# A change to a kernel

A Trainium2 kernel in raw Bass. Each change is traced through the code before it is run; then its result is given, and at the end why.

## The inputs

From the reference program:

~~~python
D_MODEL = 1024
BATCH = 1
SEQ = 1024
DEPTH = 1
DN_HEAD_DIM = 64
DN_WIDTH = D_MODEL // 4
DN_HEADS = DN_WIDTH // DN_HEAD_DIM
DN_CONV = 4
DN_CHUNK = 64
AT_HEAD_DIM = 64
AT_WIDTH = D_MODEL // 2
AT_HEADS = AT_WIDTH // AT_HEAD_DIM
WINDOWS = ((128, 1), (512, 4), (2048, 16))
AT_BLOCK = 128
N_BUCKETS = 32
MAX_DISTANCE = 2048
CV_WIDTH = D_MODEL // 4
CV_KERNEL = 31
MIX_WIDTH = DN_WIDTH + AT_WIDTH + CV_WIDTH
N_IN = 4 * DN_WIDTH + 2 * DN_HEADS + 3 * AT_WIDTH + 2 * CV_WIDTH
N_GROUPS = 4
EXPERTS_PER_GROUP = 8
N_EXPERTS = N_GROUPS * EXPERTS_PER_GROUP
TOP_K = 2
D_EXPERT = D_MODEL // 2
MOE_BLOCK = 128
NEG_INF = -1e30
EPS = 1e-6
kernel_name = 'hymba_style_deltanet_dilated_conformer_hmoe'
_drawn_inputs = setup_inputs
def setup_inputs(seed: int = 0) -> dict:
    key = jax.random.key(seed)
    ks = jax.random.split(key, 24)
    L = DEPTH
    def nrm(k, shape, scale):
        return jax.random.normal(k, shape, jnp.float32) * scale
    dt = jnp.exp(jax.random.uniform(ks[5], (L, DN_HEADS), minval=math.log(1e-3), maxval=math.log(1e-1)))
    return {
        'x': nrm(ks[0], (BATCH, SEQ, D_MODEL), 1.0),
        'norm_mix': 1.0 + nrm(ks[1], (L, D_MODEL), 0.02),
        'w_in': nrm(ks[2], (L, D_MODEL, N_IN), D_MODEL ** -0.5),
        'dn_conv': nrm(ks[3], (L, DN_CONV, 3 * DN_WIDTH), DN_CONV ** -0.5),
        'dn_a_log': jnp.log(jax.random.uniform(ks[4], (L, DN_HEADS), minval=1.0, maxval=16.0)),
        'dn_dt_bias': dt + jnp.log(-jnp.expm1(-dt)),
        'dn_out_norm': 1.0 + nrm(ks[6], (L, DN_HEAD_DIM), 0.02),
        'at_q_norm': 1.0 + nrm(ks[7], (L, AT_HEAD_DIM), 0.02),
        'at_k_norm': 1.0 + nrm(ks[8], (L, AT_HEAD_DIM), 0.02),
        'rel_bias': nrm(ks[9], (N_BUCKETS, AT_HEADS), 0.5),
        'cv_dw': nrm(ks[10], (L, CV_KERNEL, CV_WIDTH), CV_KERNEL ** -0.5),
        'cv_dw_bias': nrm(ks[11], (L, CV_WIDTH), 0.02),
        'cv_ln_g': 1.0 + nrm(ks[12], (L, CV_WIDTH), 0.02),
        'cv_ln_b': nrm(ks[13], (L, CV_WIDTH), 0.02),
        'w_out': nrm(ks[14], (L, MIX_WIDTH, D_MODEL), MIX_WIDTH ** -0.5),
        'norm_ffn': 1.0 + nrm(ks[15], (L, D_MODEL), 0.02),
        'router_group_w': nrm(ks[16], (L, D_MODEL, N_GROUPS), D_MODEL ** -0.5),
        'router_group_b': nrm(ks[17], (L, N_GROUPS), 0.01),
        'router_expert_w': nrm(ks[18], (L, D_MODEL, N_EXPERTS), D_MODEL ** -0.5),
        'router_expert_b': nrm(ks[19], (L, N_EXPERTS), 0.01),
        'ex_gate': nrm(ks[20], (L, N_EXPERTS, D_MODEL, D_EXPERT), D_MODEL ** -0.5),
        'ex_up': nrm(ks[21], (L, N_EXPERTS, D_MODEL, D_EXPERT), D_MODEL ** -0.5),
        'ex_down': nrm(ks[22], (L, N_EXPERTS, D_EXPERT, D_MODEL), D_EXPERT ** -0.5),
    }
def setup_inputs(seed=0):
    import zlib
    import numpy as np
    out = dict(_drawn_inputs(seed))
    spreads = {}
    factors = {'dn_out_norm': 12.251,
     'at_q_norm': 8.0,
     'at_k_norm': 6.009,
     'cv_ln_g': 11.572,
     'cv_ln_b': 4.465,
     'router_group_b': 17.519,
     'router_expert_b': 12.344,
     'norm_ffn': 3.178}
    for name, (base, spread) in spreads.items():
        noise = np.random.default_rng([zlib.crc32(name.encode()), seed]).standard_normal(out[name].shape)
        drawn = base * np.exp(spread * noise) if base else spread * noise
        out[name] = jnp.asarray(drawn.astype(out[name].dtype))
    for name, factor in factors.items():
        out[name] = (out[name] * factor).astype(out[name].dtype)
    return out
~~~

## The kernel

This version passes the check below. Parts that the changes do not touch are left out, as marked.

~~~python
import math
from contextlib import ExitStack
import numpy as np
import concourse.bass as bass
from concourse import mybir
F32 = mybir.dt.float32
U32 = mybir.dt.uint32
ALU = mybir.AluOpType
ACT = mybir.ActivationFunctionType
AX = mybir.AxisListType
P = 128
SEQ = 1024
# ... lines 13 to 28 left out
EXPERTS = GROUPS * PER_GROUP
# ... lines 30 to 32 left out
C_ID, C_TRI, C_ONE, C_NEG, C_BD = 0, P, 2 * P, 3 * P, 4 * P
C_IOTA = C_BD + P
C_E = C_IOTA + P
C_J = C_E + EXPERTS
C_TOK = C_J + 8
C_HALF = C_TOK + TILES
C_J128 = C_HALF + 8
# ... lines 40 to 54 stand in the diff
        elif kind == "T":
            passes.append(("three", (next(ranks["three"]), 0), (next(ranks["one"]), 0)))
        elif kind == "P":
            passes.append(("halves", (next(ranks["two"]), 0), (next(ranks["two"]), 0)))
        elif whole == 0:
            passes.append(("three", (0, 1), (next(ranks["one"]), 0)))
        elif whole == 1:
            passes.append(("halves", (1, 1), (next(ranks["two"]), 0)))
        else:
            passes.append(("three", (next(ranks["three"]), 0), (whole, 1)))
    return passes
PASSES = expert_passes()
NP = len(PASSES)
EXTRA = 20
SLOTS = NP + EXTRA
BLOCKS = {"whole": ((0, 128, 0),), "halves": ((0, 64, 0), (64, 128, 1)),
          "three": ((0, 32, 0), (32, 64, 0), (64, 96, 0), (96, 128, 1))}
OF_KIND = {kind: [n for n in range(NP) if PASSES[n][0] == kind] for kind in BLOCKS}
BY_KIND = OF_KIND["whole"] + OF_KIND["three"] + OF_KIND["halves"]
COLUMN = [BY_KIND.index(n) for n in range(NP)]
N_WHOLE, N_THREE = len(OF_KIND["whole"]), len(OF_KIND["three"])
# ... lines 76 to 78 left out
N_BUFFERS = 9
def weight_plan():
    products = []
    for n in range(NP):
        products += [("gate", n), ("up", n)] + ([("down", n - 1)] if n else [])
    products.append(("down", NP - 1))
    first, last = {}, {}
    for at, (part, n) in enumerate(products):
        for s in experts_of(n):
# ... lines 88 to 94 stand in the diff
        loads.append((part, s, b, uses[b], products[at] if at >= 0 else None))
        free.append((last[part, s], b))
    return loads
WEIGHT_LOADS = weight_plan()
BUFFER = {(part, s): b for part, s, b, _, _ in WEIGHT_LOADS}
LANDED = {(part, s): 16 * use for part, s, _, use, _ in WEIGHT_LOADS}
M_KEY, M_EYE, M_PLACE = 0, EXPERTS, 2 * EXPERTS
NMOE = M_PLACE + RANKED
# ... lines 103 to 117 left out
def shape_constants():
    j, i = np.arange(P)[:, None], np.arange(P)[None, :]
    cols = [(i == j), (j <= i), np.ones((P, P)), np.where(j <= i, 0.0, NEG)]
    cols.append(i // HD == j // HD)
    cols.append(np.broadcast_to(i, (P, P)))
    cols.append(np.broadcast_to(np.arange(EXPERTS), (P, EXPERTS)))
    cols.append(np.broadcast_to(np.arange(8), (P, 8)))
    cols.append(np.arange(P)[:, None] + P * np.arange(TILES)[None, :])
    cols.append(np.full((P, 8), -0.5))
    cols.append(np.broadcast_to(P * np.arange(8), (P, 8)))
    cols.append(np.broadcast_to(np.where(np.arange(8), P * np.arange(8), 1e9), (P, 8)))
    cols.append(np.broadcast_to(np.tile(np.arange(EXPERTS), 8), (P, 256)))
    return np.ascontiguousarray(np.concatenate([np.asarray(c, np.float32) for c in cols], 1))
def order_constants():
    part, e = np.arange(P)[:, None], np.arange(EXPERTS)[None, :]
    mine, block = part % EXPERTS, part // EXPERTS
    sides = ([(s, 0) for s in range(EXPERTS)] + [PASSES[n][1] for n in BY_KIND] + [PASSES[n][2] for n in BY_KIND[N_WHOLE:]])
# ... lines 135 to 142 stand in the diff
    rel = SEQ - 1 - np.arange(NREL)
    exact = N_BUCKETS // 2
    d = np.maximum(rel, 1).astype(np.float32)
    log_bucket = exact + (np.log(d / np.float32(exact)) / np.float32(math.log(MAX_DISTANCE / exact))
# ... lines 147 to 153 left out
def projection_steps():
    steps = [(0, "gate", c, n) for c in (0, 1) for n in (0, 1)]
# ... lines 156 to 163 left out
STEPS = projection_steps()
# ... lines 165 to 182 left out
def mixer_schedule():
    attention = []
    for m in range(N_STEPS + 1):
        if m + 1 < N_STEPS:
            attention.append((("scores", m + 1, 0), 0.45))
        if m:
            attention.append((("values", m - 1), 0.3 * (attention_step(m - 1)[1] + 1) + 0.5))
            if m % 4 == 0:
                attention.append((("att", m // 4 - 1), 0))
        attention.append(("slot", 0))
        if m < N_STEPS:
            attention.append((("turn", m), 0.3 * (attention_step(m)[1] + 1) + 0.5))
            if m % 4 == 3:
                attention.append((("rz", m // 4), 0))
        if m + 1 < N_STEPS and len(score_chunks(m + 1)) > 1:
            attention.append((("scores", m + 1, 1), 0.45))
        if m < N_STEPS and m % 4 == 3:
            attention.append((("zt", m // 4), 0.5))
        attention.append(("slot", 0))
    pieces = []
    phases = (TILES + 1) * DN_LAG
    for phase in range(phases):
        i, k = divmod(phase, DN_LAG)
        at = phase / phases
        if i:
            pieces.append((("dn", i - 1, k + DN_LAG), at))
        if i < TILES:
            pieces.append((("dn", i, k), at + 0.5 / phases))
    first = [("scores", 0, c) for c in range(len(score_chunks(0)))]
    out = []
    for t in range(TILES):
        out.append(("v", t))
        if t >= TILES - 1 - len(first) and first:
            out.append(first.pop(0))
    out += first
    total, done = 0.97 * sum(c for _, c in attention), 0
# ... lines 219 to 229 left out
def build(nc, a, out, debug_stop=None):
    ctx = ExitStack()
    with ctx:
        def sem(name):
            return ctx.enter_context(nc.semaphore(name))
        arena = ctx.enter_context(nc.sbuf_tensor("arena", [P, 53200], F32))
        ps = ctx.enter_context(nc.psum_tensor("ps", [P, 8, 512], F32))
        def cut(at, *dims):
            size = int(np.prod(dims))
            flat = arena[:, at:at + size]
            if len(dims) == 1:
                return flat
            names = "abcd"[:len(dims)]
            return flat.rearrange("p (%s) -> p %s" % (" ".join(names), " ".join(names)),
                                  **{n: d for n, d in zip(names[1:], dims[1:])})
        A, B, C, DV, E, F, G, H, I, J = 0, 8192, 16512, 24704, 28800, 34964, 41108, 43220, 45328, 47376
# ... lines 246 to 257 left out
        cst = cut(J, NCONST)
# ... lines 259 to 302 left out
        assert K + 3840 <= 53200
# ... lines 304 to 306 left out
        w_out = [cut(at, D) for at in (C, C + SEQ, C + 2 * SEQ, C + 4 * SEQ, C + 5 * SEQ, C + 6 * SEQ, B, B + D)]
        xs = cut(A, 2, D)
        g_ffn = cut(B + 2048, D)
        router = cut(B + 3072, KC, 8 + EXPERTS)
        logits = cut(B + 3400, TILES, 8 + EXPERTS)
# ... lines 312 to 316 left out
        gtop_i = cut(r0 + 128, TILES, 8).bitcast(U32)
        em = cut(r0 + 192, TILES, EXPERTS)
        etop = cut(r0 + 448, TILES, 8)
        etop_i = cut(r0 + 512, TILES, 8).bitcast(U32)
# ... lines 321 to 332 left out
        before = cut(r0 + 1664, TILES, EXPERTS)
        rtmp = cut(r0 + 2176, 2, 2, EXPERTS)
        e_count = cut(r0 + 2432, EXPERTS)
# ... lines 336 to 346 left out
        tok_of = cut(r1 + 864, SLOTS).bitcast(U32)
        dst_of = cut(r1 + 928, SLOTS).bitcast(U32)
        ov_e_f = cut(r1 + 784, EXTRA)
        ov_e = cut(r1 + 804, EXTRA).bitcast(U32)
        n_ov = cut(r1 + 824, 8).bitcast(U32)
        gates = cut(r1 + 840, 2, TILES)
        tok_b = cut(r1 + 856, 2).bitcast(U32)
        dst_t = cut(r1 + 862, 2)
        row_b = cut(r1 + 858, 2).bitcast(U32)
        gate_b = cut(r1 + 1006, 2).bitcast(U32)
        moe_at = A + 7168
        moe_c = cut(moe_at, NMOE)
        assert NMOE <= 144 and RANKED <= 72
        codeT = cut(moe_at + 144, P)
        perm = cut(moe_at + 272, RANKED)
        key_row = cut(moe_at + 344, EXPERTS)
        key_tmp = cut(moe_at + 376, EXPERTS)
        key_col = cut(moe_at + 408, 1)
        rank_col = cut(moe_at + 409, 1)
        rank_diag = cut(moe_at + 410, EXPERTS)
        rank_row = cut(moe_at + 442, EXPERTS)
        covered = cut(moe_at + 474, EXPERTS)
        covered_p = cut(moe_at + 506, EXPERTS)
        expert_of = cut(moe_at + 538, EXPERTS).bitcast(U32)
        row_gate = cut(moe_at + 570, NP + 2)
        left_code = cut(moe_at + 600, 256)
# ... lines 373 to 379 stand in the diff
        weights_at = (E, E + WSIZE, C, C + WSIZE, E + 2 * WSIZE, C + 2 * WSIZE, B + WSIZE, B, A)
        w_in_buf = [cut(at, KC, DE) for at in weights_at]
        w_down_buf = [cut(at, FC, D) for at in weights_at]
        hg = cut(G, 2, D)
# ... lines 384 to 390 left out
        ident = cst[:, C_ID:C_ID + P]
        tri = cst[:, C_TRI:C_TRI + P]
        ones = cst[:, C_ONE:C_ONE + P]
        negm = cst[:, C_NEG:C_NEG + P]
        bd = cst[:, C_BD:C_BD + P]
        half_neg = cst[:, C_HALF:C_HALF + 8]
# ... lines 397 to 503 left out
        rank_mm = sem("rank_mm")
        hots_done = sem("hots_done")
        list_v = sem("list_v")
        list_mm = sem("list_mm")
        slots_ready = sem("slots_ready")
        sides_ready = sem("sides_ready")
# ... lines 510 to 515 stand in the diff
        experts_known = sem("experts_known")
        weights_in = [sem(f"weights_in{n}") for n in range(N_BUFFERS)]
        extra_in = [sem(f"extra_in{n}") for n in range(2)]
        extra_down_in = [sem(f"extra_down_in{n}") for n in range(2)]
# ... lines 520 to 546 left out
        def sides_of(n):
            return {"whole": ((0, 128),), "three": ((0, 96), (96, 128)), "halves": ((0, 64), (64, 128))}[PASSES[n][0]]
        def landed_from(u, last):
            return 16 * sum(len(sides_of(n)) for n in range(last + 1) if n % 2 == u)
        def extras_loop(eng, body, before_them=None):
            more = eng.value_load(n_ov[0:1, 0:1], min_val=0, max_val=EXTRA)
# ... lines 553 to 559 left out
        def act_taken(step):
            glu = [n for n, s in enumerate(STEPS[:step + 1]) if s[1] == "glu"]
            return (dve_took, len(glu)) if STEPS[step][1] == "glu" else (act_took, step + 1 - len(glu))
        group_end = {g: max(n for n, s in enumerate(STEPS) if s[0] == g) + 1 for g in range(6)}
# ... lines 564 to 580 left out
        for ev in SCHEDULE:
            if ev[0] == "turn":
                TURNS += [("p", ev[1], g, c) for g, c in turn_groups(ev[1])]
            elif ev[0] == "zt":
                TURNS.append(("z", ev[1], 0, 4))
        TAKER = ["v" if (n % 2 and TURNS[n][0] == "p") else "a" for n in range(len(TURNS))]
        def taken(idx):
            who = TAKER[idx]
            return (s_turned_a if who == "a" else s_turned_v), TAKER[:idx + 1].count(who)
        first_turn = {}
        last_turn = {}
        for n, (kind, m, g, c) in enumerate(TURNS):
# ... lines 593 to 601 left out
        def _(sp):
            sp.dma_start(cst, a["constants"]).then_inc(consts_in, 16)
            for t in range(TILES):
                sp.dma_start(x_all[:, t, :], a["x"][t * P:(t + 1) * P, :]).then_inc(x_in[t], 16)
            for g, (c0, width) in enumerate(WGROUPS):
# ... lines 607 to 659 left out
            sp.dma_start(moe_c, a["order"]).then_inc(order_in, 16)
            sp.wait_ge(s_turned_a, TAKER.count("a"))
            sp.wait_ge(s_turned_v, TAKER.count("v"))
# ... lines 663 to 666 left out
            sp.wait_ge(d_dve, len(DVE_ORDER))
            sp.wait_ge(d_pe, len(PE_ORDER))
            used = {"gate": gate_mm, "up": up_mm, "down": down_mm}
            def load_weights(part, buf, expert, landed):
# ... lines 671 to 677 stand in the diff
                sp.dma_start(h2_dram[t * P:(t + 1) * P, :], h2s[:, t % 2, :]).then_inc(h2_out[t % 2], 16)
                if t + 2 < TILES:
                    sp.wait_ge(x2_out[t % 2], 16 * (t // 2 + 1))
                    sp.wait_ge(x2_sq, t + 1)
# ... lines 682 to 692 stand in the diff
                        sp.wait_ge(x2_out[u], 16 * TILES // 2)
                    sp.wait_ge(x2_sq, TILES)
                    sp.wait_ge(route_v, 1)
                elif weights_at[b] == A:
                    sp.wait_ge(gates_done, 1)
                expert = sp.value_load(expert_of[0:1, s:s + 1], min_val=0, max_val=EXPERTS - 1)
                load_weights(part, b, expert, weights_in[b])
            sp.wait_ge(extras_ready, 1)
            sp.wait_ge(down_mm, NP)
            def extra_weights(slot, u, pair):
                expert = sp.value_load(ov_e[0:1, bass.ds(2 * pair + u, 1)], min_val=0, max_val=EXPERTS - 1)
                sp.wait_ge(up_mm, slot - 1)
                load_weights("gate", u, expert, extra_in[u])
                load_weights("up", 2 + u, expert, extra_in[u])
                sp.wait_ge(down_mm, slot - 1)
                load_weights("down", 4 + u, expert, extra_down_in[u])
# ... lines 709 to 711 left out
        def _(pe):
            mm, tr = nc.tensor.matmul, nc.tensor.transpose
            pe.wait_ge(consts_in, 16)
            for t in range(TILES):
# ... lines 716 to 718 left out
                for half in range(2):
                    for c in range(4):
                        k = 4 * half + c
                        last = tr(ps[:, 2 * (t % 2) + half, c * P:(c + 1) * P], x_all[:, t, k * P:(k + 1) * P], ident)
# ... lines 723 to 725 left out
            for c in range(3):
                last = mm(ps[0:AT_HEADS, 5 + c, 0:384], par[0:N_BUCKETS + 1, P_RB:P_RB + AT_HEADS],
# ... lines 728 to 730 left out
            def turn_qk(j):
# ... lines 732 to 734 left out
                for c in range(4):
                    last = tr(ps[:, 4 + j % 2, c * P:(c + 1) * P], stage[:, j % 2, c * P:(c + 1) * P], ident)
                last.then_inc(qk_turned, 1)
            def sums_of_squares():
                pe.wait_ge(gate_v, 2)
                pe.wait_ge(cv_varsb, 1)
                mm(ps[:, 6, 0:32], tri, g_col, start=True, stop=True)
                mm(ps[:, 6, 32:64], ones, g_col, start=True, stop=True)
                pe.wait_ge(dn_squared, 4)
                heads = bd[:, 0:P:HD]
                for t in range(TILES):
                    for c in range(4):
                        at = 64 + (c // 2) * 32 + 4 * t + 2 * (c % 2)
                        last = mm(ps[:, 6, at:at + 2], dn_sq[:, c, t * P:(t + 1) * P], heads, start=True, stop=True)
                last.then_inc(sums_mm, 1)
            def chunk_decay(t):
# ... lines 751 to 755 left out
                for h in range(4):
                    mm(ps[:, 7, h * P:(h + 1) * P], g_col[:, 4 * t + h:4 * t + h + 1].to_broadcast([P, P]), tri,
                       start=True, stop=True)
                for c in range(4):
                    last = tr(ps[:, 6, c * P:(c + 1) * P], dconv[:, 2 + c, t * P:(t + 1) * P], ident)
                last.then_inc(chunk_pe, 1)
            def chunk_gram(t):
                pe.wait_ge(chunk_v, 2 * t + 1)
                for h in range(4):
                    rows = slice(HD * (h % 2), HD * (h % 2) + HD)
                    k_t = dconv[rows, 2 + h // 2, t * P:(t + 1) * P]
                    last = mm(ps[:, 6 + h % 2, (h // 2) * P:(h // 2 + 1) * P], k_t, k_t, start=True, stop=True)
                last.then_inc(chunk_pe, 1)
            def project(n):
                g, kind, c, m = STEPS[n]
# ... lines 771 to 894 left out
            for ev in SCHEDULE:
# ... lines 896 to 899 left out
                elif ev[0] == "scores":
# ... lines 901 to 907 left out
                    for hh in range(2):
                        rows = slice(HD * hh, HD * hh + HD)
                        last = mm(ps[:, 6 + hh, 0:w], qkT[rows, 0, pair, i * P:(i + 1) * P],
# ... lines 911 to 914 left out
                elif ev[0] == "turn":
# ... lines 916 to 918 left out
                    for g, cnt in turn_groups(m):
                        if idx >= 2:
                            pe.wait_ge(*taken(idx - 2))
                        for c in range(cnt):
# ... lines 923 to 925 left out
                            last = tr(ps[:, TB + idx % 2, c * P:(c + 1) * P], prob[m % 2][:, hh, b * P:(b + 1) * P], ident)
                        last.then_inc(s_turn, 1)
                        idx += 1
                elif ev[0] == "values":
# ... lines 930 to 937 left out
                    for b in range(i + 1):
                        for hh in range(2):
                            j = hh * (i + 1) + b
                            last = mm(ps[HD * hh:HD * hh + HD, PV, i % 4 * P:(i % 4 + 1) * P],
# ... lines 942 to 944 left out
                elif ev[0] == "zt":
# ... lines 946 to 948 left out
                    for c in range(4):
                        last = tr(ps[:, TB + idx % 2, c * P:(c + 1) * P], rzx[:, c * P:(c + 1) * P], ident)
# ... lines 951 to 956 left out
            def out_rows(t, half):
                if t >= 2 and half == 0:
                    pe.wait_ge(x2_done, t - 1)
                for k in range(KC):
                    last = mm(ps[:, 2 * (t % 2) + half, :], mixT(k, t),
# ... lines 962 to 964 left out
            def turn_x2(t):
# ... lines 966 to 968 left out
                for k in range(KC):
                    last = tr(ps[:, 4 + k // 4, (k % 4) * P:(k % 4 + 1) * P], xs[:, t % 2, k * P:(k + 1) * P], ident)
                last.then_inc(h2_turned, 1)
            def logits_of(t):
# ... lines 973 to 979 left out
                for k in range(KC):
                    last = mm(ps[:, 6, 0:8 + EXPERTS], h2T[:, t % 2, k, :], router[:, k, :], start=(k == 0), stop=(k == KC - 1))
                last.then_inc(logit_mm, 1)
            def ranks_of(t, at=64):
                pe.wait_ge(hots_done, t + 1)
                if t:
                    pe.wait_ge(rank_sb, min(t, TILES - 2))
                mm(ps[:, 6, at:at + 32], tri, hots[:, t, :], start=True, stop=False)
                last = mm(ps[:, 6, at:at + 32], ones, before[:, t, :], start=False, stop=True)
                if t == TILES - 1:
                    mm(ps[:, 6, 128:160], ones, hots[:, t, :], start=True, stop=False)
                    last = mm(ps[:, 6, 128:160], ones, before[:, t, :], start=False, stop=True)
                last.then_inc(rank_mm, 1)
            def list_of(t):
                for m in (2 * t, 2 * t + 1):
                    pe.wait_ge(list_v, m + 1)
                    mm(ps[:, 7, 0:256], r_hot[:, m % 2, :], r_val[:, m % 2, :], start=(m == 0), stop=(m == 2 * TILES - 1))\
                        .then_inc(list_mm, 1)
            def experts_by_rank():
                pe.wait_ge(order_done, 1)
                mm(ps[:, 4, 0:EXPERTS], cst[0:EXPERTS, C_TOK:C_TOK + 1].to_broadcast([EXPERTS, P]), perm[0:EXPERTS, 0:EXPERTS],
                   start=True, stop=True)
                mm(ps[:, 4, 40:40 + EXPERTS], ones[0:EXPERTS, :], rank_diag[0:EXPERTS, :], start=True, stop=True)\
                    .then_inc(order_mm, 1)
            def rows_by_rank():
                pe.wait_ge(codeT_done, 1)
                tr(ps[0:2 * EXPERTS, 5, 128:256], code[:, 0:2 * EXPERTS], ident).then_inc(list_mm, 1)
                pe.wait_ge(codeT_done, 2)
                both = slice(0, 2 * EXPERTS)
                mm(ps[:, 5, 0:NP], codeT[both, :], perm[both, EXPERTS:EXPERTS + NP], start=True, stop=True)
                right = EXPERTS + NP
                mm(ps[96:P, 5, N_WHOLE:N_WHOLE + N_THREE], codeT[both, 0:32], perm[both, right:right + N_THREE],
                   start=True, stop=True)
                mm(ps[64:P, 5, N_WHOLE + N_THREE:NP], codeT[both, 0:64], perm[both, right + N_THREE:RANKED],
# ... lines 1014 to 1018 left out
            for t in range(TILES):
                out_rows(t, 0)
                if t:
# ... lines 1022 to 1027 stand in the diff
                if t >= 2:
                    list_of(t - 2)
            turn_x2(TILES - 1)
            logits_of(TILES - 1)
# ... lines 1032 to 1038 left out
            def turn_rows(slot, u, landed):
# ... lines 1040 to 1042 left out
                for k in range(KC):
                    last = tr(ps[:, k // 4, (k % 4) * P:(k % 4 + 1) * P], hg[:, u, :].rearrange("p (c k) -> p k c", k=KC)[:, k, :], ident)
                last.then_inc(rows_turned, 1)
            def turn_act(slot):
                pe.wait_ge(act_done, slot + 1)
                at_least(pe, actT_done, slot)
                for k in range(FC):
                    last = tr(ps[:, 4, k * P:(k + 1) * P], act_g.rearrange("p (c k) -> p k c", k=FC)[:, k, :], ident)
                last.then_inc(act_turned, 1)
            def times_weights(to, rowsT, n_k, weights, blocks, cols):
                for k in range(n_k):
                    for r0, r1, buf in blocks:
                        last = mm(ps[r0:r1, to, :], rowsT[:, k, r0:r1], weights[buf][:, k, cols],
                                  start=(k == 0), stop=(k == n_k - 1))
                return last
            def landed_for(part, n):
                for s in experts_of(n):
                    pe.wait_ge(weights_in[BUFFER[part, s]], LANDED[part, s])
                return [(r0, r1, BUFFER[part, PASSES[n][1 + side][0]]) for r0, r1, side in BLOCKS[PASSES[n][0]]]
            def gate_up(n):
# ... lines 1063 to 1065 left out
                blocks = landed_for("gate", n)
                times_weights(2, hgT[:, n % 2], KC, w_in_buf, blocks, slice(0, DE)).then_inc(gate_mm, 1)
                at_least(pe, act_done, n)
                blocks = landed_for("up", n)
                times_weights(3, hgT[:, n % 2], KC, w_in_buf, blocks, slice(0, DE)).then_inc(up_mm, 1)
            def down(n):
                pe.wait_ge(actT_done, n + 1)
                at_least(pe, y_v, n)
                blocks = landed_for("down", n)
# ... lines 1075 to 1082 stand in the diff
                if n + 1 < NP:
                    turn_rows(n + 1, (n + 1) % 2, 16 * ((n + 1) // 2 + 1))
                if n:
                    down(n - 1)
                turn_act(n)
            down(NP - 1)
# ... lines 1089 to 1107 left out
        def _(v):
            tt, ts, stt = nc.vector.tensor_tensor, nc.vector.tensor_scalar, nc.vector.scalar_tensor_tensor
# ... lines 1110 to 1121 left out
            for n, (g, kind, c, m) in enumerate(STEPS):
                if kind == "glu":
# ... lines 1124 to 1128 left out
            for c in range(2):
                ts(yc[:, c, :], ypad[:, c, 0:SEQ], par[:, P_CVW + c * CV_TAPS:P_CVW + c * CV_TAPS + 1],
                   par[:, P_CVB + c:P_CVB + c + 1], ALU.mult, ALU.add).then_inc(tap_done, 1)
            for tap in range(1, CV_TAPS):
                for c in range(2):
                    v.wait_ge(tap_done, 2 * tap + c - 1)
                    col = P_CVW + c * CV_TAPS + tap
                    stt(yc[:, c, :], ypad[:, c, tap:tap + SEQ], par[:, col:col + 1], yc[:, c, :],
                        ALU.mult, ALU.add).then_inc(tap_done, 1)
            v.wait_ge(cv_mean, 1)
            for half in range(2):
                for c in range(2):
                    seg = yc[:, c, half * 512:(half + 1) * 512]
                    last = stt(seg, ps[:, 6 + half, :], -1.0 / CV_W, seg, ALU.mult, ALU.add)
            last.then_inc(cv_centred, 1)
            def dn_conv(c):
# ... lines 1145 to 1147 left out
                ts(dconv[:, c, :], dpad[:, c, 0:SEQ], par[:, w0:w0 + 1], None, ALU.mult)
                for tap in range(1, DN_TAPS):
                    nc.vector.drain()
                    last = stt(dconv[:, c, :], dpad[:, c, tap:tap + SEQ], par[:, w0 + tap:w0 + tap + 1], dconv[:, c, :],
# ... lines 1152 to 1198 left out
            for j in range(16):
# ... lines 1200 to 1226 left out
                if j < 8:
                    ts(ss2[:, j % 2, :], ss2[:, j % 2, :], HD * EPS, None, ALU.add).then_inc(qk_ss, 1)
                else:
                    ts(ss2[:, j % 2, :], ss2[:, j % 2, :], 1.0 / HD, EPS, ALU.mult, ALU.add).then_inc(qk_ss, 1)
# ... lines 1231 to 1243 left out
            for c in range(31):
                below, done = 31 - c, c + 1
# ... lines 1246 to 1261 left out
            def dn(i, k):
# ... lines 1263 to 1316 left out
                elif piece == "osum":
# ... lines 1318 to 1320 left out
                    stt(dss[:, 0:4], dss[:, 0:4], 1.0 / HD, q_eps[:, ti], ALU.mult, ALU.add).then_inc(d_dve, 1)
# ... lines 1322 to 1328 left out
            for ev in SCHEDULE:
                if ev[0] == "scores":
# ... lines 1331 to 1349 left out
                    else:
# ... lines 1351 to 1354 left out
                        ts(nmx[:, m % 2, :], mx[:, m % 2, 0, :], -1.0, None, ALU.mult).then_inc(s_max, 1)
# ... lines 1356 to 1390 left out
            def gained(t):
# ... lines 1392 to 1394 left out
                stt(h2s[:, t % 2, :], xs[:, t % 2, :], rs[:, t:t + 1], g_ffn, ALU.mult, ALU.mult).then_inc(h2_done, 1)
            def choose(t):
                v.wait_ge(logit_mm, t + 1)
                v.wait_ge(x2_rs, t + 1)
                stt(logits[:, t, :], ps[:, 6, 0:8 + EXPERTS], rs[:, t:t + 1], par[:, P_RBIAS:P_RBIAS + 8 + EXPERTS],
# ... lines 1400 to 1403 left out
                nc.vector.max_index(gtop_i[:, t, :], gtop[:, t, :], logits[:, t, 0:8])
                if t:
                    tt(before[:, t, :], before[:, t - 1, :], hots[:, t - 1, :], ALU.add)
                nc.vector.drain()
                tt(g_hot[:, t, :], cst[:, C_J:C_J + 4], gtop_i[:, t, 0:1].to_broadcast([P, 4]), ALU.is_equal)
                nc.vector.drain()
                ts(g_hot[:, t, :], g_hot[:, t, :], -1.0, -NEG, ALU.add, ALU.mult)
# ... lines 1411 to 1416 left out
                nc.vector.max_index(etop_i[:, t, :], etop[:, t, :], em[:, t, :])
                nc.vector.drain()
                tt(hot[:, :, t, :], bc_f(cst[:, C_E:C_E + EXPERTS], 2), bc_h(etop_i[:, t, 0:2], EXPERTS), ALU.is_equal)
# ... lines 1420 to 1422 left out
            def place(t0, n):
                ts_, last = slice(t0, t0 + n), t0 + n == TILES
                v.wait_ge(rank_mm, t0 + n)
                ranks = ps[:, 6, 64:64 + 32 * n].rearrange("p (t e) -> p t e", t=n)
                over_choice = lambda x: x.unsqueeze(1).to_broadcast([P, 2, n, x.shape[2]])
                over_block = lambda x: x.unsqueeze(3).to_broadcast([P, 2, n, 8])
                blocks = lambda at: cst[:, at:at + 8].unsqueeze(1).unsqueeze(1).to_broadcast([P, 2, n, 8])
                tt(rtmp[:, :, 0:n, :], over_choice(ranks), hot[:, :, ts_, :], ALU.mult)
                if last:
                    nc.vector.tensor_copy(e_count, ps[:, 6, 128:160])
                nc.vector.drain().then_inc(rank_sb, 1)
                nc.vector.tensor_reduce(rk_k[:, :, ts_], rtmp[:, :, 0:n, :], AX.X, ALU.add)
                if last:
                    v.wait_ge(order_in, 16)
                    stt(key_row, e_count, float(EXPERTS), moe_c[:, M_KEY:M_KEY + EXPERTS], ALU.mult, ALU.add)
                nc.vector.drain()
                tt(jhot[:, :, ts_, :], over_block(rk_k[:, :, ts_]), blocks(C_THR), ALU.is_gt)
                if last:
                    stt(key_tmp, key_row, 1.0, moe_c[:, M_EYE:M_EYE + EXPERTS], ALU.mult, ALU.mult, accum_out=key_col)
                nc.vector.drain()
                nc.vector.tensor_reduce(jn[:, :, ts_], jhot[:, :, ts_, :], AX.X, ALU.add)
                if last:
                    stt(key_tmp, key_row, key_col, ones[:, 0:EXPERTS], ALU.is_gt, ALU.mult, accum_out=rank_col)
                nc.vector.drain()
                if last:
                    tt(perm, moe_c[:, M_PLACE:M_PLACE + RANKED], rank_col.to_broadcast([P, RANKED]), ALU.is_equal)
                    ts(rank_diag, moe_c[:, M_EYE:M_EYE + EXPERTS], rank_col, None, ALU.mult)
                stt(rmod[:, :, ts_], jn[:, :, ts_], -float(P), rk_k[:, :, ts_], ALU.mult, ALU.add)
                tt(jhot[:, :, ts_, :], over_block(jn[:, :, ts_]), blocks(C_J), ALU.is_equal)
# ... lines 1452 to 1454 left out
                for c in range(2):
                    stt(jhot[:, c, ts_, :], cst[:, C_TOK + t0:C_TOK + t0 + n].unsqueeze(2).to_broadcast([P, n, 8]),
                        float(c * SEQ + 1), jhot[:, c, ts_, :], ALU.add, ALU.mult)
                nc.vector.drain()
                for t in range(t0, t0 + n):
                    for c in range(2):
                        at_least(v, list_mm, 2 * t + c - 1)
                        ts(r_hot[:, c, :], cst[:, C_IOTA:C_IOTA + P], rmod[:, c, t:t + 1], -1.0, ALU.subtract, ALU.is_equal)
                        tt(r_val[:, c, :].rearrange("p (j e) -> p e j", j=8), bc_h(hot[:, c, t, :], 8),
                           bc_f(jhot[:, c, t, :], EXPERTS), ALU.mult)
                        nc.vector.drain().then_inc(list_v, 1)
                        if last and (t, c) == (t0, 0):
# ... lines 1467 to 1472 stand in the diff
            tt(router, router, par[:, P_GFFN:P_GFFN + KC].unsqueeze(2).to_broadcast([P, KC, 8 + EXPERTS]), ALU.mult)
            nc.vector.drain().then_inc(router_sb, 1)
            for t in range(TILES):
                residual(t)
                if t:
                    choose(t - 1)
# ... lines 1479 to 1484 stand in the diff
            tt(e_diff, etop[:, :, 1], etop[:, :, 0], ALU.subtract)
            nc.vector.drain().then_inc(route_v, 1)
            def rows_of_blocks(first, last):
                b = slice(first, last)
                ts(tok_f[:, b], slots[:, b], float(SEQ), -float(SEQ), ALU.is_ge, ALU.mult)
                ts(dst_f[:, b], slots[:, b], 0.0, 4.0 * SEQ, ALU.is_lt, ALU.mult)
# ... lines 1491 to 1497 left out
            nc.vector.tensor_copy(rank_row, ps[:, 4, 40:40 + EXPERTS])
            v.wait_ge(order_mm, 2)
            ts(slots[:, 0:NP], ps[:, 5, 0:NP], -1.0, None, ALU.add)
# ... lines 1501 to 1503 left out
            for n, r1 in enumerate((96.0, 64.0)):
                ts(not_left[:, n:n + 1], cst[:, C_TOK:C_TOK + 1], r1, 4.0 * SEQ, ALU.is_ge, ALU.mult)
            nc.vector.drain()
            for n, (c0, c1) in enumerate(((N_WHOLE, N_WHOLE + N_THREE), (N_WHOLE + N_THREE, NP))):
                here = slice(c0 - N_WHOLE, c1 - N_WHOLE)
                ts(side_f[:, 0, here], tok_f[:, c0:c1], not_left[:, n:n + 1], None, ALU.add)
                ts(side_f[:, 1, here], tok_f[:, c0:c1], not_left[:, n:n + 1], 4.0 * SEQ, ALU.subtract, ALU.add)
# ... lines 1511 to 1515 left out
            ts(gates[:, 0, :], e_diff, 1.0, None, ALU.add)
# ... lines 1517 to 1520 left out
            nc.vector.drain()
            tt(gates[:, 1, :], gates[:, 0, :], e_diff, ALU.mult)
            nc.vector.drain().then_inc(gates_done, 1)
# ... lines 1524 to 1538 stand in the diff
                ts(covered_p, covered, cst[:, C_TOK:C_TOK + 1], None, ALU.subtract)
                tt(by_block(active), bc_f(cst[:, C_J128:C_J128 + 8], EXPERTS), bc_h(covered, 8), ALU.max)
                ts(key_tmp, covered, -float(P), None, ALU.add)
                nc.vector.drain()
                tt(by_block(otmp), bc_f(cst[:, C_J128:C_J128 + 8], EXPERTS), bc_h(covered_p, 8), ALU.is_ge)
                nc.vector.drain()
                tt(left_code, otmp, code, ALU.mult)
                tt(by_block(slot_of), bc_h(e_count, 8), by_block(active), ALU.is_gt)
                nc.vector.drain()
                tt(by_block(otmp), bc_f(cst[:, C_J128:C_J128 + 8], EXPERTS), bc_h(key_tmp, 8), ALU.is_gt)
# ... lines 1549 to 1557 left out
            def extra_slot(m):
                stt(otmp, slot_of, float(m + 1), left_code, ALU.is_equal, ALU.mult, accum_out=slots[:, NP + m:NP + m + 1])
                nc.vector.drain()
                stt(otmp, slot_of, float(m + 1), cst[:, C_EJ:C_EJ + 256], ALU.is_equal, ALU.mult, accum_out=ov_e_f[:, m:m + 1])
                nc.vector.drain()
            def extras_known():
                ts(slots[:, NP:SLOTS], slots[:, NP:SLOTS], -1.0, None, ALU.add)
# ... lines 1565 to 1577 left out
            def result(slot, u, free, gated, gate):
# ... lines 1579 to 1581 left out
                ts(ys[:, u, :], ps[:, 5:7, :].rearrange("p b n -> p (b n)"), gate, None, ALU.mult).then_inc(y_v, 1)
# ... lines 1583 to 1604 left out
        def _(act):
# ... lines 1606 to 1783 left out
            def gate(slot):
# ... lines 1785 to 1808 left out
        def _(pool):
            tt, ts = nc.gpsimd.tensor_tensor, nc.gpsimd.tensor_scalar
            pool.wait_ge(consts_in, 16)
            for t in range(TILES):
                pool.wait_ge(sumsq_done, t + 1)
                ts(ss[:, t:t + 1], ss[:, t:t + 1], 1.0 / D, EPS, ALU.mult, ALU.add).then_inc(meansq_done, 1)
# ... lines 1815 to 1849 left out
            for t in range(TILES):
                pool.wait_ge(x2_sq, t + 1)
                ts(ss[:, t:t + 1], ss[:, t:t + 1], 1.0 / D, EPS, ALU.mult, ALU.add).then_inc(x2_ms, 1)
# ... lines 1853 to 1958 left out
~~~

## The check

Each version is built for the chip and then run in the instruction-level simulator with its race detector on. The run must end, and the outputs must be finite and agree with the reference within bounds. A version can fail by a data race, a semaphore race, a deadlock, NaN or inf, wrong values, a read of memory that it has not written, or a refusal by the build. The simulator fills memory that was never written with NaN and refuses most reads of bytes that still belong to an earlier tile. The race detector takes semaphore waits and drains, with what follows from them, as order. Queue order serves between TensorE's matmuls and transposes, except in the row-tile case below; on another engine it does not order a compute instruction's write after an earlier compute instruction's read, whatever the distance. It also counts as data races, when nothing orders them, two engines on one PSUM bank and 32-partition quadrant, reads included; two matmuls from different row tiles of one tiling mode into one bank and quadrant; and two Pool instructions in which different Q7 cores both read or both write the same 16 partitions, the cores being counted from each operand's start partition. A wait on an engine's compute instruction covers its earlier compute instructions. Most reads of SBUF or PSUM bytes last written under another tensor's name are refused, padding included.

## Change 1, to the kernel above

~~~diff
--- before.py
+++ after.py
@@ -40,15 +40,14 @@
 C_THR = C_J128 + 8
 C_EJ = C_THR + 8
 NCONST = C_EJ + 256
-FIXED = ()
-N_FIXED = len(FIXED)
+N_EARLY, EARLY_TILES, EARLY_RANK = 2, 4, 5
 def expert_passes():
-    ranks = {"whole": iter(range(8)), "three": iter(range(8, 14)), "two": iter(range(14, 27 - N_FIXED)),
-             "one": iter(range(27 - N_FIXED, EXPERTS - N_FIXED)), "fixed": iter(range(EXPERTS - N_FIXED, EXPERTS))}
+    ranks = {"whole": iter(range(6)), "three": iter(range(6, 12)), "two": iter(range(12, 25)),
+             "one": iter(range(25, EXPERTS - N_EARLY)), "early": iter(range(EXPERTS - N_EARLY, EXPERTS))}
     passes, whole = [], None
-    for kind in "PWRPWRWRTTPPWRWWWPPTTW":
+    for kind in "FFPPPWRTPWRWRTTWRWTPPW":
         if kind == "F":
-            passes.append(("whole", (next(ranks["fixed"]), 0), None))
+            passes.append(("whole", (next(ranks["early"]), 0), None))
         elif kind == "W":
             whole = next(ranks["whole"])
             passes.append(("whole", (whole, 0), None))
@@ -88,7 +87,7 @@
             first.setdefault((part, s), at)
             last[part, s] = at
     free, uses, loads = [(-1, b) for b in range(N_BUFFERS)], [0] * N_BUFFERS, []
-    for part, s in sorted(first, key=lambda load: (load[1] < EXPERTS - N_FIXED, first[load])):
+    for part, s in sorted(first, key=lambda load: (load[1] < EXPERTS - N_EARLY, first[load])):
         free.sort()
         at, b = free.pop(0)
         uses[b] += 1
@@ -135,8 +134,6 @@
     rank = np.array([s for s, _ in sides])[None, :]
     of_block = np.array([b for _, b in sides])[None, :]
     key = EXPERTS - 1.0 - e
-    for n, expert in enumerate(FIXED):
-        key = key - 1e6 * (n + 1) * (e == expert)
     cols = [np.broadcast_to(key, (P, EXPERTS)), (e == mine), np.where(block == of_block, rank, -1)]
     return np.ascontiguousarray(np.concatenate([np.asarray(c, np.float32) for c in cols], 1))
 def distance_constants():
@@ -373,7 +370,10 @@
         side_f = cut(moe_at + 856, 2, NP - N_WHOLE)
         side_rows = cut(moe_at + 856 + 2 * NP, 2, NP - N_WHOLE).bitcast(U32)
         not_left = cut(moe_at + 856 + 4 * NP, 2)
-        assert moe_at + 858 + 4 * NP <= B
+        early_top = cut(moe_at + 860 + 4 * NP, 8)
+        early_i = cut(moe_at + 868 + 4 * NP, 8).bitcast(U32)
+        early_f = cut(moe_at + 876 + 4 * NP, N_EARLY)
+        assert moe_at + 880 + 4 * NP <= B
         gates_T = cut(r1 + 256, P)
         tok_t = cut(r1 + 1000, 2)
         WSIZE = KC * DE
@@ -510,6 +510,8 @@
         extras_ready = sem("extras_ready")
         hg_zero = sem("hg_zero")
         order_in = sem("order_in")
+        early_mm = sem("early_mm")
+        early_known = sem("early_known")
         order_done = sem("order_done")
         order_mm = sem("order_mm")
         codeT_done = sem("codeT_done")
@@ -671,7 +673,16 @@
                 places = w_down_buf if part == "down" else w_in_buf
                 return sp.dma_start(places[buf], a[f"ex_{part}"][bass.ds(expert, 1), :, :]
                                     .rearrange("e (p k) n -> p (e k) n", p=P)).then_inc(landed, 16)
+            def load_early(part, n):
+                b = BUFFER[part, EXPERTS - N_EARLY + n]
+                load_weights(part, b, early_experts[n], weights_in[b])
             for t in range(TILES):
+                if t == EARLY_TILES + 2:
+                    sp.wait_ge(early_known, 1)
+                    early_experts = [sp.value_load(early_i[0:1, EARLY_RANK + n:EARLY_RANK + n + 1], min_val=0,
+                                                   max_val=EXPERTS - 1) for n in range(N_EARLY)]
+                    for part, n in (("gate", 0), ("up", 0), ("down", 0), ("down", 1)):
+                        load_early(part, n)
                 sp.wait_ge(x2_done, t + 1)
                 sp.dma_start(out[t * P:(t + 1) * P, :], xs[:, t % 2, :]).then_inc(x2_out[t % 2], 16)
                 sp.wait_ge(h2_done, t + 1)
@@ -682,11 +693,15 @@
                     sp.wait_ge(h2_turned, t + 1)
                     sp.dma_start(xs[:, t % 2, :], a["x"][(t + 2) * P:(t + 3) * P, :]).then_inc(xs_in[t % 2], 16)
             sp.wait_ge(out_mm, TILES)
+            load_early("gate", 1)
+            load_early("up", 1)
             sp.wait_ge(experts_known, 1)
             for part, s, b, use, freed in WEIGHT_LOADS:
+                if s >= EXPERTS - N_EARLY:
+                    continue
                 if freed:
                     sp.wait_ge(used[freed[0]], freed[1] + 1)
-                elif b == 2:
+                elif weights_at[b] == B + WSIZE:
                     sp.wait_ge(rows_in[0], 16)
                 elif weights_at[b] == B:
                     for u in range(2):
@@ -1022,6 +1037,8 @@
                     turn_x2(t - 1)
                 if t >= 2:
                     ranks_of(t - 2)
+                if t == EARLY_TILES + 2:
+                    mm(ps[:, 6, 128:160], ones, before[:, EARLY_TILES, :], start=True, stop=True).then_inc(early_mm, 1)
                 out_rows(t, 1)
                 if t:
                     logits_of(t - 1)
@@ -1075,8 +1092,13 @@
                 for half in range(2):
                     last = times_weights(5 + half, actT, FC, w_down_buf, blocks, slice(half * 512, (half + 1) * 512))
                 last.then_inc(down_mm, 1)
+            def keep_busy(count):
+                for _ in range(count):
+                    mm(ps[:, 2, :], ident, cst[:, 0:512], start=True, stop=True)
+            keep_busy(3)
             pe.wait_ge(gates_done, 1)
             tr(ps[0:2 * TILES, 6, 128:256], gates.rearrange("p c t -> p (c t)"), ident).then_inc(gates_turned, 1)
+            keep_busy(2)
             turn_rows(0, 0, 16)
             for n in range(NP):
                 gate_up(n)
@@ -1467,6 +1489,23 @@
                             v.wait_ge(order_mm, 1)
                             nc.vector.tensor_copy(expert_of[0:1, :], ps[0:1, 4, 0:EXPERTS])
                             nc.vector.drain().then_inc(experts_known, 1)
+            def choose_early():
+                key = moe_c[:, M_KEY:M_KEY + EXPERTS]
+                v.wait_ge(early_mm, 1)
+                v.wait_ge(order_in, 16)
+                stt(key_row, ps[:, 6, 128:160], float(EXPERTS), key, ALU.mult, ALU.add)
+                nc.vector.drain()
+                nc.vector.max(early_top, key_row)
+                nc.vector.drain()
+                nc.vector.max_index(early_i, early_top, key_row)
+                nc.vector.drain().then_inc(early_known, 1)
+                nc.vector.tensor_copy(early_f, early_i[:, EARLY_RANK:EARLY_RANK + N_EARLY])
+                nc.vector.drain()
+                for n in range(N_EARLY):
+                    ts(key_tmp, cst[:, C_IOTA:C_IOTA + EXPERTS], early_f[:, n:n + 1], -1e6 * (n + 1), ALU.is_equal, ALU.mult)
+                    nc.vector.drain()
+                    tt(key, key, key_tmp, ALU.add)
+                    nc.vector.drain()
             nc.vector.memset(before[:, 0, :], 0.0)
             nc.vector.memset(zero256, 0.0)
             nc.vector.memset(row_gate, 0.0)
@@ -1479,6 +1518,8 @@
                 gained(t)
                 if 1 <= t < TILES - 1:
                     place(t - 1, 1)
+                if t == EARLY_TILES + 1:
+                    choose_early()
             choose(TILES - 1)
             place(TILES - 2, 2)
             tt(gexp, logits[:, :, 0:4], gtop[:, :, 0:1].to_broadcast([P, TILES, 4]), ALU.subtract)
@@ -1524,15 +1565,14 @@
             by_block = lambda x: x.rearrange("p (j e) -> p e j", j=8)
             def rows_left():
                 v.wait_ge(codeT_done, 1)
-                ts(covered, rank_row, 27.0 - N_FIXED, 1.0, ALU.is_lt, ALU.add)
-                for below in (14.0, 8.0, 4.0, 2.0, 1.0):
+                ts(covered, rank_row, 25.0, 1.0, ALU.is_lt, ALU.add)
+                for below in (12.0, 6.0, 4.0, 2.0, 1.0):
                     nc.vector.drain()
                     stt(covered, rank_row, below, covered, ALU.is_lt, ALU.add)
-                if N_FIXED:
-                    nc.vector.drain()
-                    ts(rank_row, rank_row, EXPERTS - N_FIXED - 0.5, 3.0, ALU.is_gt, ALU.mult)
-                    nc.vector.drain()
-                    tt(covered, covered, rank_row, ALU.add)
+                nc.vector.drain()
+                ts(rank_row, rank_row, EXPERTS - N_EARLY - 0.5, 3.0, ALU.is_gt, ALU.mult)
+                nc.vector.drain()
+                tt(covered, covered, rank_row, ALU.add)
                 nc.vector.drain()
                 ts(covered, covered, 32.0, None, ALU.mult)
                 nc.vector.drain()
~~~

### Trace

1. The hunks in order.
- Constants: `FIXED` and `N_FIXED` go; `N_EARLY, EARLY_TILES, EARLY_RANK = 2, 4, 5` come in. The rank ranges and the pass string change.
- `weight_plan`: the sort key uses `N_EARLY`.
- `order_constants`: the fixed-expert key offset is removed.
- SBUF: `early_top`, `early_i` and `early_f` are added behind `not_left`.
- Semaphores `early_mm` and `early_known` are added.
- SP: four loads at t == 6, two after `out_mm`; the early experts are skipped in the main loop, and the `rows_in` wait moves to the buffer at `B + WSIZE`.
- PE: one matmul into `ps[:, 6, 128:160]` at t == 6; `keep_busy` matmuls into bank 2.
- DVE: `choose_early()` at t == 5; `rows_left` gets new thresholds.

2. Do the passes consume exactly their ranks? "FFPPPWRTPWRWRTTWRWTPPW" has F 2, P 6, W 6, R 4, T 4, which is 22.
- The R passes follow whole = 0, 1, 2 and 3, so they draw one "one", one "two" and two "three".
- "three": 4 + 2 = 6, `range(6, 12)`. "two": 12 + 1 = 13, `range(12, 25)`. "one": 4 + 1 = 5, `range(25, 30)`. "early" is 30 and 31.
- Kinds: whole 8, three 4 + 3 = 7, halves 6 + 1 = 7. The counts close.

3. Does `covered` agree with those passes? In units of 32 rows:
- Rank 0 gives 7 (128 + 96 rows), rank 1 gives 6 (128 + 64), ranks 2 and 3 give 5 (128 + 32), ranks 4 and 5 give 4.
- Ranks 6 to 11 give 3, ranks 12 to 24 give 2, ranks 25 to 29 give 1.
- Ranks 30 and 31 give 1 + 3 = 4, by `EXPERTS - N_EARLY - 0.5` = 29.5 and the factor 3.
All match. Drains separate the in-place rewrite of `rank_row` from the reads around it.

4. Do the early experts get ranks 30 and 31? `key` loses 1e6 for n = 0 and 2e6 for n = 1. A live key is at most 32 times a count of at most 2048, plus 31, so it stays below 1e5. The counts of greater keys are then 30 and 31. All these integers are below 2^24, hence exact in fp32. Keys are distinct, so `max_index` meets no tie. The copy of `early_i` to `early_f` and both uses of `key_tmp` have drains between them.

5. Space: NP = 22, so `early_top` starts at moe_at + 948 and the assert is at 7168 + 968 = 8136, under B = 8192. The weight buffer at A covers 0 to 4096 and does not reach it. `order_in` is awaited before `moe_c` is read.

6. Which buffers take the early loads? The sort puts gate30, up30, gate31, up31, down30, down31 into buffers 0 to 5.
- The loads at t == 6 go to 0, 1, 4 and 5: columns 28800 to 41088, and 24704 to 28800.
- Buffers 2 and 3 (16512 to 24704) overlap `w_out` and wait for `out_mm`, TILES.
- Each is a first use, so `LANDED` is 16, which matches one increment.
- Whether `mixT` or a tile-loop buffer lies in columns 24704 to 41088 is in lines left out, so that question stays open.
- In the main loop buffer 6 comes first and waits for `rows_in[0]`, so 7 and 8 follow it.

7. Can the new waits form a cycle? SP at t = 6 waits for `early_known`, which needs DVE at t = 5 past `early_mm`, from PE at t = 6. PE needs `x2_done` 5 for `out_rows(6, 0)`, the tile-5 `xs` data for `turn_x2(5)`, and `hots_done` 5 from `choose(4)`. All of these come before `choose_early`. The x rows of tile 6 were requested by SP at t = 4. The printed waits form no cycle.

8. Is the source of the early matmul written? It reads `before[:, 4, :]`, the sum of `hots` for tiles 0 to 3. `choose(4)` writes it, and `ranks_of(4)` just ahead on PE has waited for `hots_done` 5. That read is covered.

9. Is its destination free of other engines? PE at t = 6 runs:
- `ranks_of(4)`: its second matmul ends in `last.then_inc(rank_mm, 1)`, bringing the value to 5;
- then at once `mm(ps[:, 6, 128:160], ones, before[:, EARLY_TILES, :], ...).then_inc(early_mm, 1)`.
DVE at t = 5 runs `place(4, 1)`:
- `v.wait_ge(rank_mm, t0 + n)`, the value 5;
- `tt(rtmp[:, :, 0:n, :], over_choice(ranks), hot..., ALU.mult)`, which reads `ps[:, 6, 64:96]`;
- `nc.vector.drain().then_inc(rank_sb, 1)`, bringing `rank_sb` to 5.
Both touch bank 6 on all four quadrants. Does PE wait for `rank_sb` 5 between the two matmuls? The wait in `ranks_of(4)` is `min(t, TILES - 2)` = 4, satisfied by `place(3, 1)`. The added line has no wait.

10. Could the order be fixed from the DVE side? `v.wait_ge(early_mm, 1)` stands in `choose_early()`, called after `place(t - 1, 1)`. The bank read comes before that wait. So nothing puts the early matmul before the read, and nothing puts it after.

11. Do disjoint columns excuse it? The Trainium skill's PSUM page says two engines on one bank and quadrant collide even on disjoint columns, and asks for guarding by bank and quadrant. The existing total at t = 7 uses the same columns but is issued before the `rank_mm` increment, so the reader waits for it as well. The new matmul stands after the increment, which is what removes that cover.

12. The read in `choose_early`, `stt(key_row, ps[:, 6, 128:160], ...)`, comes after `early_mm`. `logits_of(5)` on PE writes bank 6 after `out_rows(6, 1)`. Its waits are left out. The first increment after this read is `early_known`, which only SP is shown to await. That is a possible second conflict, not needed for the finding.

13. `keep_busy` reads `cst[:, 0:512]`, loaded at the start, and writes bank 2, one fp32 bank of 512 columns. `gate_up(0)` later overwrites it with a starting matmul on the same queue. Its relation to the last residual read of bank 2 depends partly on lines 1032 to 1038, left out; `turn_x2(7)` transposes the summed `xs` data, which points to that read being done.

14. Weighing: the rank tables, coverage, keys, space and semaphore progress close. The early matmul on bank 6 against the DVE read in `place(4, 1)` has no order in either direction on any schedule, since its printed neighbours hold no wait. It is met at t = 6, before any output could be compared. The possible conflict of step 12 and the unseen layout of step 6 rank below it and would also be data races. The forecast is a PSUM bank race.

Verdict before the run: it fails with a data race (chance of passing: 5 in 100).

### Result

The version failed with a data race.

~~~text
PsumBankConflict: PSUM bank conflict (core 0): DVE READ(ps) and the earlier PE WRITE(ps) both use PSUM bank 6, partitions 0-31, and nothing orders them: the earlier instruction is PE instruction #1984 and engine DVE is only synchronized with PE instructions through #1983.
Prior Instruction I-4307 :  PE Matmult out=[dt.float32@ps_set+3200:[[4096, 128], [1, 32]]] in=[dt.float32@arena_set+3840:[[53200, 128], [1, 32]], dt.float32@arena_set+47632:[[53200, 128], [1, 128]]] start_tensor_calc=True stop_tensor_calc=True tile_size=(128, 128) tile_position=(0, 0)  update:S[early_mm]++1
Current Instruction I-8033 : DVE TensorTensor wait:S[rank_mm]>=5 out=[dt.float32@arena_set+4224:[[53200, 128], [64, 2], [1, 32]]] in=[dt.float32@ps_set+3136:[[4096, 128], [0, 2], [1, 32]], dt.float32@arena_set+3072:[[53200, 128], [256, 2], [1, 32]]] op=AluOpType.mult 
~~~

## Trying a fix

Step 9 found this: PE #1984, updating `early_mm`, is the unguarded bank 6 write; the DVE TensorTensor waiting for `rank_mm` 5 is the read in `place(4, 1)`, synchronized only through #1983. The same patch must also guard the read named in step 12.

~~~diff
--- before.py
+++ after.py
@@ -1000,4 +1000,6 @@
                 if t:
                     pe.wait_ge(rank_sb, min(t, TILES - 2))
+                if t == EARLY_TILES:
+                    mm(ps[:, 6, 128:160], ones, before[:, t, :], start=True, stop=True).then_inc(early_mm, 1)
                 mm(ps[:, 6, at:at + 32], tri, hots[:, t, :], start=True, stop=False)
                 last = mm(ps[:, 6, at:at + 32], ones, before[:, t, :], start=False, stop=True)
@@ -1038,7 +1040,7 @@
                 if t >= 2:
                     ranks_of(t - 2)
+                out_rows(t, 1)
                 if t == EARLY_TILES + 2:
-                    mm(ps[:, 6, 128:160], ones, before[:, EARLY_TILES, :], start=True, stop=True).then_inc(early_mm, 1)
-                out_rows(t, 1)
+                    pe.wait_ge(early_known, 1)
                 if t:
                     logits_of(t - 1)
~~~

Issued before the rank products, the early product is covered by `rank_mm` 5 and has the same `hots_done` and `rank_sb` waits. `early_known` then holds `logits_of(5)` until `choose_early` has read bank 6; DVE reaches it without that product, so no cycle appears. Separate columns keep the values intact. The remaining risk is a hidden overlap of the early weight buffers in columns 24704 to 41088 with left-out tensors. Chance of passing: 80 in 100.

The patched version passed the check.

The run confirms that the two orders suffice in the simulator; the patched version was not run on a chip. Moving the matmul cures the reported fault. No run tested the move without the `early_known` wait, and "must also guard" guesses at waits of `logits_of` left out. That wait also holds `logits_of(5)` through `nc.vector.max` and `nc.vector.max_index`, giving up that overlap; an increment on the drain after the `key_row` read would do.

## Why change 1 failed

The deciding rule, in the check's text and on the Trainium skill's PSUM page, is that two engines may not use one bank and quadrant at once, even in disjoint columns. Before the change, `rank_mm` covered the bank 6 products of `ranks_of(4)`, and PE issued no unguarded write to that bank straight after it.

A chip would be exposed too: one semaphore value releases the read just as the next matmul starts. The page reports an error status and wrong read data.

The trace in hindsight. The forecast of the trace was right. Step 9 decided it, with step 10 closing the other direction and step 11 the excuse of disjoint columns. Recounted and found to hold: 22 passes, `early_top` at moe_at + 948, the assert at 8136, and the early load ranges.

Step 12's suspicion, the PSUM read in `choose_early` against `logits_of(5)`, rests on left-out waits. The patched version orders that pair, so the runs do not show whether it was a fault. The open layout in step 6 and the bank 2 question in step 13 also rested on left-out lines. Both parts remain in the patched version, so the simulator raised no objection to either.

To carry over. When a matmul is added to a PSUM bank and quadrant that another engine uses, check for each of that engine's accesses that the matmul is issued no later than the TensorE compute instruction or drain whose semaphore increment releases the access, or waits until the access is done. Disjoint columns of the bank give no protection.
